# A change to a kernel

A Trainium2 kernel in raw Bass. Each change is traced through the code before it is run; then its result is given, and at the end why.

## The inputs

From the reference program:

~~~python
D_MODEL = 1024
BATCH = 1
SEQ = 512
DEPTH = 1
DEC_BATCH = 8
DEC_SEQ = 16
PAST_LEN = 1024
CHUNK = 64
CONV_W = 4
LRU_WIDTH = 1024
LRU_HEADS = 8
LRU_BLOCK = LRU_WIDTH // LRU_HEADS
LRU_C = 8.0
D_INNER = 2 * D_MODEL
SSD_HEAD_DIM = 64
SSD_HEADS = D_INNER // SSD_HEAD_DIM
SSD_GROUPS = 4
HEADS_PER_GROUP = SSD_HEADS // SSD_GROUPS
D_STATE = 128
SSD_CONV_DIM = D_INNER + 2 * SSD_GROUPS * D_STATE
N_BRANCH = 2
FFN_DIM = 2816
EPS = 1e-6
IN_COLS = 2 * LRU_WIDTH + D_INNER + SSD_CONV_DIM + SSD_HEADS + N_BRANCH * D_MODEL
kernel_name = 'hybrid_rglru_ssd_macaron_stream_step'
~~~

The reference program's inputs, by name, type and shape:

~~~text
x_prompt: float32 [1, 512, 1024]
x_sample: float32 [8, 16, 1024]
state_lru_conv: float32 [1, 8, 3, 1024]
state_lru_h: float32 [1, 8, 1024]
state_ssd_conv: float32 [1, 8, 3, 3072]
state_ssd_h: float32 [1, 8, 32, 64, 128]
norm_ffn1_g: float32 [1, 1024]
ffn1_w_up: float32 [1, 1024, 5632]
ffn1_w_down: float32 [1, 2816, 1024]
norm_mix_g: float32 [1, 1024]
w_in: float32 [1, 1024, 9248]
b_gate: float32 [1, 2048]
lru_conv_w: float32 [1, 4, 1024]
lru_conv_b: float32 [1, 1024]
lru_w_rg: float32 [1, 8, 128, 128]
lru_b_rg: float32 [1, 1024]
lru_w_ig: float32 [1, 8, 128, 128]
lru_b_ig: float32 [1, 1024]
lru_lambda: float32 [1, 1024]
ssd_conv_w: float32 [1, 4, 3072]
ssd_conv_b: float32 [1, 3072]
ssd_dt_bias: float32 [1, 32]
ssd_A_log: float32 [1, 32]
ssd_D: float32 [1, 32]
ssd_norm_g: float32 [1, 2048]
w_br_lru: float32 [1, 1024, 1024]
w_br_ssd: float32 [1, 2048, 1024]
w_out: float32 [1, 1024, 1024]
norm_ffn2_g: float32 [1, 1024]
ffn2_w_up: float32 [1, 1024, 5632]
ffn2_w_down: float32 [1, 2816, 1024]
norm_final_g: float32 [1024]
~~~

## The kernel

This version passes the check below. Parts that the changes do not touch are left out, as marked.

~~~python
from contextlib import ExitStack
import concourse.bass as bass
from concourse import mybir
F32 = mybir.dt.float32
F32R = mybir.dt.float32r
ACT = mybir.ActivationFunctionType
ALU = mybir.AluOpType
P = 128
D_MODEL = 1024
SEQ, DEC_B, DEC_L = 512, 8, 16
TOK = SEQ + DEC_B * DEC_L
HALF = TOK // 2
KT = D_MODEL // P
NT = TOK // P
# ... lines 15 to 17 left out
GROUPS, HPG = 4, 8
PAIRS = HPG // 2
D_INNER = 2048
CONV_TILES = KT + 24
COL_GATE, COL_Z, COL_XBC, COL_DT, COL_MIX = 1024, 2048, 4096, 7168, 7200
HIST = 3
EXT_P = HIST + SEQ
EXT = EXT_P + DEC_B * (HIST + DEC_L)
TAIL = HIST * (1 + DEC_B)
# ... lines 27 to 29 left out
UP_UNITS = [2 * n for n in FFN_GROUPS]
FFN_UNITS = sum(UP_UNITS) + 8 * len(FFN_GROUPS)
PRE_OUTS = 2 + 2 * NT
# ... lines 33 to 42 stand in the diff
U_END, O_FIN = U_FFN2 + FFN_UNITS, O_FFN2 + FFN_UNITS
V_SCW, V_SCB, V_LCB = 0, 96, 120
V_LCW, V_BR, V_BI, V_LAM, V_NF1, V_NMIX, V_NF2, V_SNG, V_BG = (128 + x for x in (0, 32, 40, 48, 56, 64, 72, 80, 96))
V_SET1 = 112
def norm_index(kind):
    return {"ffn1": 0, "mix": 1, "grp": 2, "ffn2": 2 + GROUPS}[kind]
SQ_FFN1, SQ_MIX, SQ_GRP, SQ_FFN2 = 0, KT, 2 * KT, 2 * KT + GROUPS * PAIRS
# ... lines 50 to 58 left out
SP, SP_GRP = 7, 4 * 7 + 6
DT_V, DT_A = 16, 8
N_PARAMS, N_CONST = 17, 18
SEMAPHORES = """const xin0 xin1 xin2 xin3 xin4 params w_in0 w_in1 w_hi_done w_lo_done out_ready out_free
# ... lines 63 to 69 stand in the diff
def halves(ap):
    return ap.rearrange("p (h c) -> p h c", h=2)
def sampled(ap):
    return ap.rearrange("p (b c) -> p b c", b=DEC_B)
def layer(nc, x_prompt, x_sample, state_lru_conv, state_lru_h, state_ssd_conv, state_ssd_h,
# ... lines 75 to 77 left out
          w_br_lru, w_br_ssd, w_out, norm_ffn2_g, ffn2_w_up, ffn2_w_down, norm_final_g,
# ... lines 79 to 81 left out
    with ctx:
        def sb(stack, name, shape, dt=F32):
            return stack.enter_context(nc.sbuf_tensor(name, shape, dt))
        s = {n: ctx.enter_context(nc.semaphore(n)) for n in SEMAPHORES}
        resid = sb(ctx, "resid", [P, KT, TOK])
        act_hi = sb(ctx, "act_hi", [P, KT, TOK], F32R)
        act_lo = sb(ctx, "act_lo", [P, KT, TOK], F32R)
# ... lines 89 to 108 left out
        rtmp = sb(ctx, "rtmp", [P, TOK])
# ... lines 110 to 116 left out
        with ExitStack() as sc:
            h_hi = sb(sc, "h_hi", [P, 8, TOK], F32R)
            h_lo = sb(sc, "h_lo", [P, 8, TOK], F32R)
            ff_t = sb(sc, "ff_t", [P, TOK])
            ff_a = sb(sc, "ff_a", [P, TOK])
            ff_h = sb(sc, "ff_h", [P, TOK])
            tail_rows = sb(sc, "tail_rows", [TAIL, CONV_TILES * P])
            htail_rows = sb(sc, "htail_rows", [1 + DEC_B, D_MODEL])
            g_fin = sb(sc, "g_fin", [P, D_MODEL])
            y_out = sb(sc, "y_out", [P, 2, D_MODEL])
            fin = sb(sc, "fin", [P, 8, NT])
        y_sq = squares[:, :, 0:512]
        mix = ExitStack()
        acc_ssd = sb(mix, "acc_ssd", [P, KT, TOK])
# ... lines 131 to 137 stand in the diff
        with ExitStack() as sc:
            w_gates = sb(sc, "w_gates", [P, 2, P])
            xc, t_r, t_i, l_a, l_t2, l_a2, l_u, g_2, g_q, g_t, h_seq = (
                sb(sc, n, [P, TOK]) for n in
# ... lines 142 to 156 left out
        xf = sb(mix, "xf", [P, PAIRS + 2, TOK])
        sz = sb(mix, "sz", [P, PAIRS, TOK])
# ... lines 159 to 173 left out
        with ExitStack() as sc:
            yn_hi = sb(sc, "yn_hi", [P, PAIRS, TOK], F32R)
            yn_lo = sb(sc, "yn_lo", [P, PAIRS, TOK], F32R)
        mix.close()
        pu = [ctx.enter_context(nc.psum_tensor(f"pu{i}", [P, 2, 512], F32)) for i in range(2)]
# ... lines 179 to 184 stand in the diff
            return pu[o % 2][:, :, 0:HALF]
        FFNS = ((U_FFN1, O_FFN1, 0, ffn1_w_up[0], ffn1_w_down[0]),
                (U_FFN2, O_FFN2, 22, ffn2_w_up[0], ffn2_w_down[0]))
        W_IN = w_in[0]
# ... lines 189 to 191 left out
        def ffn_plan(u, o, ci):
            for gi, n in enumerate(FFN_GROUPS):
# ... lines 194 to 197 left out
        def _(sp):
            def load(k, base, per, i, src, nk=KT, wide=False):
                side = (base + k) % 2
                if not (isinstance(i, int) and base + per * i + k < 2):
                    sp.wait_ge(s["w_lo_done"], per * i + (base + k - 1))
                dst = w_raw[:, side, 0:nk, :]
                if wide:
                    dst = w_raw[:, side, :, :].rearrange("p (k two) c -> p k (two c)", two=2)
                sp.dma_start(dst, src).then_inc(s[f"w_in{side}"], 16)
            def cols(w, c, k0=0, nk=KT, width=P):
                return w[k0 * P:(k0 + nk) * P, bass.ds(c, width)].rearrange("(k p) c -> p k c", p=P)
            def load_ffn(u, o, ci, w_up, w_down, first):
                tile0 = 0
                for gi, n, uu, _, _, ud, _ in ffn_plan(u, o, ci):
# ... lines 212 to 219 left out
                    with sp.Fori(0, KT // 2) as i:
                        for k in range(2):
                            load(k, ud, 2, i, cols(w_down, i * (2 * P) + k * P, tile0, n), n)
                    tile0 += n
            for t in range(NT):
                src = x_prompt[0, t * P:(t + 1) * P, :] if t < NT - 1 else x_sample.rearrange("b l d -> (b l) d")
                sp.dma_start(x_rows[:, t, :], src).then_inc(s[f"xin{t}"], 16)
            load_ffn(*FFNS[0], True)
            with sp.Fori(0, KT) as j:
                for k in range(2):
                    load(k, U_LRU, 2, j, cols(W_IN, j * P + k * COL_GATE))
            load(0, U_DT, 1, 0, cols(W_IN, COL_DT))
            with sp.Fori(0, GROUPS) as g:
                for k in range(PAIRS):
                    load(k, U_GRP, GRP_UNITS, g, cols(W_IN, g * 512 + (COL_XBC + k * P)))
# ... lines 235 to 249 stand in the diff
            load_ffn(*FFNS[1], False)
            for t in range(NT):
                sp.wait_ge(s["out_free"], O_FIN + t + 1)
                dst = y_prompt[0, t * P:(t + 1) * P, :] if t < NT - 1 else y_sample.rearrange("b l d -> (b l) d")
                sp.dma_start(dst, y_out[:, t % 2, :]).then_inc(s["y_dma"], 16)
                if t < NT - 1:
                    sp.wait_ge(s["y_dma"], 16 * (t + 1))
            sp.wait_ge(s["y_dma"], 16 * NT)
        @block.gpsimd
        def _(pool):
# ... lines 260 to 287 left out
            pool.wait_ge(s["out_free"], O_LRU)
            pool.dma_start(x_spill, resid[:, :, :].rearrange("p k t -> p (k t)")).then_inc(s["spill"], 16)
            pool.memset(ext[:, 0:HIST], 0.0).then_inc(s["hist_in"], 1)
            pool.memset(acc_ssd[:, 0, :], 0.0).then_inc(s["htail_in"], 1)
            pool.memset(acc_ssd[:, 1:KT, :], 0.0).then_inc(s["acc_zero"], 1)
            def history(n, c):
                pool.wait_ge(s["conv"], n * 7 + 1)
                dst = ext[:, EXT_P:EXT].rearrange("p (b c) -> p b c", b=DEC_B)[:, :, 0:HIST]
                src = hist[:, bass.ds(c, 1), :].rearrange("p o (b w) -> p (o b) w", b=DEC_B)
                pool.tensor_copy(dst, src).then_inc(s["hist_in"], 1)
            def last_rows(n, c):
                pool.wait_ge(s["ext_in"], n * 3 + 3)
                dst = tail[:, bass.ds(c, 1), :].rearrange("p o w -> p (o w)")
                pool.tensor_copy(dst[:, 0:HIST], ext[:, SEQ:EXT_P]).then_inc(s["tail_in"], 1)
                src = ext[:, EXT_P:EXT].rearrange("p (b c) -> p b c", b=DEC_B)[:, :, DEC_L:DEC_L + HIST]
                pool.tensor_copy(dst[:, HIST:TAIL].rearrange("p (b w) -> p b w", b=DEC_B), src).then_inc(s["tail_in"], 1)
                pool.wait_ge(s["tail_in"], n * 2 + 2)
            with pool.Fori(0, KT) as j:
                pool.wait_ge(s["gates_mm"], j + 1)
                pool.dma_start(w_gates[:, 0, :], lru_w_rg[0, bass.ds(j, 1)].rearrange("o i j -> i (o j)")).then_inc(s["wg_in"], 16)
                pool.dma_start(w_gates[:, 1, :], lru_w_ig[0, bass.ds(j, 1)].rearrange("o i j -> i (o j)")).then_inc(s["wg_in"], 16)
# ... lines 309 to 313 left out
                pool.tensor_copy(dst[:, 1:1 + DEC_B], h_seq[:, SEQ + DEC_L - 1:TOK:DEC_L]).then_inc(s["htail_in"], 1)
# ... lines 315 to 318 left out
            with pool.Fori(0, GROUPS) as g:
                pool.wait_ge(s["out_free"], g * GRP_OUTS + O_GRP)
                pool.dma_start(e_g[:, :], e_spill[bass.ds(g * HPG, HPG), :]).then_inc(s["eg_in"], 16)
                with nc.allow_non_contiguous_dma(reason="one number per head"):
                    pool.dma_start(d_g[:, :], ssd_D[0, bass.ds(g * HPG, HPG)].rearrange("(h o) -> h o", o=1)).then_inc(s["eg_in"], 16)
                pool.memset(ht[:, :, :], 0.0).then_inc(s["ht_zero"], 1)
                def load_state(qq):
                    for a in range(2):
                        pool.dma_start(h0[:, a, :, :], h_src[bass.ds(g * PAIRS + (2 * qq + a), 1)].rearrange(
                            "o r b n -> r (o b) n")).then_inc(s["h0_in"], 16)
# ... lines 329 to 334 left out
                for t in range(NT):
# ... lines 336 to 338 left out
                    for part, dst in ((da_hr, m_hi), (da_lo, m_lo)):
                        col = part[:, t, bass.ds(g * HPG, HPG)]
                        if part is da_hr:
                            col = col.bitcast(F32)
                        pool.tensor_tensor(dst[:, :, :], col.unsqueeze(2).to_broadcast([P, HPG, P]), le,
# ... lines 344 to 347 left out
                                   ALU.mult).then_inc(s["bseq"], 1)
                pool.wait_ge(s["hs_out"], g * 64 + 32)
# ... lines 350 to 355 stand in the diff
            pool.dma_start(lru_conv_p[0, 0], tail_rows[0:HIST, 0:D_MODEL]).then_inc(s["tails_out"], 16)
            pool.dma_start(ssd_conv_p[0, 0], tail_rows[0:HIST, D_MODEL:]).then_inc(s["tails_out"], 16)
            pool.dma_start(lru_conv_s[0].rearrange("b w c -> (b w) c"), tail_rows[HIST:TAIL, 0:D_MODEL]).then_inc(s["tails_out"], 16)
            pool.dma_start(ssd_conv_s[0].rearrange("b w c -> (b w) c"), tail_rows[HIST:TAIL, D_MODEL:]).then_inc(s["tails_out"], 16)
            pool.dma_start(lru_h_p[0], htail_rows[0:1, :]).then_inc(s["tails_out"], 16)
            pool.dma_start(lru_h_s[0], htail_rows[1:1 + DEC_B, :]).then_inc(s["tails_out"], 16)
            pool.dma_start(g_fin[:, :], norm_final_g.rearrange("(o d) -> o d", o=1).to_broadcast([P, D_MODEL])).then_inc(s["gfin"], 16)
# ... lines 363 to 365 left out
        def _(pe):
            def open_out(o):
                if not (isinstance(o, int) and o < 2):
                    pe.wait_ge(s["out_free"], o - 1)
            def products(dst, side, tiles, hi, lo, ready=None):
                n, at, ins = 3 * len(tiles), 0, None
                for k, c in tiles:
                    if ready:
                        ready(k)
                    for w, a in ((w_hi, hi), (w_hi, lo), (w_lo, hi)):
                        for h in range(2):
                            ins = pe.matmul(dst[:, h, :], w[:, side, c, :], a[:, k, h * HALF:(h + 1) * HALF],
                                            start=(at == 0), stop=(at == n - 1))
                        at += 1
                ins.then_inc(s["out_ready"], 1)
            def unit(ub, ob, per_u, per_o, i, hi, lo, nk=KT, ready=None):
                pe.wait_ge(s["w_lo_done"], i * per_u + (ub + 1))
                open_out(i * per_o + ob)
                products(out(ob), ub % 2, [(t, t) for t in range(nk)], hi, lo, ready)
# ... lines 385 to 392 left out
            def ffn(u, o, ci, sq0):
                norm_sum(sq0, KT)
                def cut(k):
                    pe.wait_ge(s["xl_done"], sq0 + (k + 1))
                for gi, n, uu, ou, cc, ud, od in ffn_plan(u, o, ci):
                    with pe.Fori(0, n) as i:
                        for k in range(2):
                            unit(uu + k, ou + k, 2, 2, i, act_hi, act_lo,
                                 ready=cut if gi == 0 and k == 0 else None)
# ... lines 402 to 431 left out
            with pe.Fori(0, KT) as j:
                for k in range(2):
                    unit(U_LRU + k, O_LRU + k, 2, 2, j, act_hi, act_lo,
                         ready=(lambda t: pe.wait_ge(s["xl_done"], SQ_MIX + t + 1)) if k == 0 else None)
# ... lines 436 to 457 left out
            with pe.Fori(0, GROUPS) as g:
                def grp_unit(k, nk=KT):
                    unit(U_GRP + k, O_GRP + k, GRP_UNITS, GRP_OUTS, g, act_hi, act_lo)
                def sv(t, step):
                    pe.wait_ge(s["ssd_v"], g * SV_GRP + (SV * t + step))
                def scores(t):
                    tile = slice(t * P, (t + 1) * P)
                    if t == 0:
                        pe.wait_ge(s["xb_out"], g * 6 + 6)
# ... lines 467 to 479 left out
                    else:
                        pe.wait_ge(s["hp_cp"], g + 1)
# ... lines 482 to 487 left out
                def inner(t):
# ... lines 489 to 493 left out
                    ins.then_inc(s["ssd_p"], 1)
                    for q in range(PAIRS):
# ... lines 496 to 501 stand in the diff
                for q in range(PAIRS):
                    c = q * (DEC_B + 1)
                    pe.matmul(pn[1][:, 0, c:c + DEC_B], sel[:, q, :], e_g[:, SEQ + DEC_L - 1:TOK:DEC_L],
                              start=True, stop=True)
# ... lines 506 to 514 stand in the diff
                    for q in range(PAIRS):
                        ins = pe.matmul(pn[0][:, 1, q * P:(q + 1) * P],
                                        ht[:, 2 * q:2 * q + 2, :].rearrange("n a b -> n (a b)"),
                                        xf[:, PAIRS + 1, t * P:(t + 1) * P], start=True, stop=True)
# ... lines 519 to 525 left out
                ins.then_inc(s["hp_mm"], 1)
                scores(NT - 1)
                inner(NT - 1)
                pe.wait_ge(s["bseq"], g + 1)
# ... lines 530 to 543 stand in the diff
                                            xf[:, PAIRS + 1, c:c + DEC_L], start=True, stop=True)
# ... lines 545 to 551 stand in the diff
                            ins = pe.matmul(pu[o % 2][:, b, :], xdd[:, 2 * q:2 * q + 2, :].rearrange("p h d -> p (h d)"),
# ... lines 553 to 572 stand in the diff
                         ready=(lambda t: pe.wait_ge(s["ml_done"], t + 1)) if k == 0 else None)
            for a in range(4):
                o = O_TAIL + a
# ... lines 576 to 585 left out
            pe.wait_ge(s["out_free"], O_FIN)
# ... lines 587 to 593 left out
        def _(act):
            def cut_weights(u, per, i):
                side = u % 2
                act.wait_ge(s[f"w_in{side}"], i * (8 * per) + 16 * (u // 2 + 1))
                act.activation(w_hi[:, side, :, :], w_raw[:, side, :, :], ACT.Copy).then_inc(s["w_hi_done"], 1)
            def take(u, o, per_u, per_o, i, ahead=True):
                act.wait_ge(s["out_ready"], i * per_o + (o + 1))
                if ahead:
                    cut_weights(u + 2, per_u, i)
            def norm(n, sq0, src, count, scale, ready):
                for k in range(count):
                    ready(k)
                    if k >= 2:
                        act.wait_ge(s["sq_summed"], sq0 + (k - 1))
                    act.activation(squares[:, k % 2, :], src[:, k, :], ACT.Square).then_inc(s["sq_done"], 1)
                act.wait_ge(s["sq_summed"], sq0 + count)
                act.activation(halves(rtmp[:, :]), pn[0][:, :, 0:HALF], ACT.Ln, scale=scale,
                               bias=eps_col[:, 0:1]).then_inc(s["rs_act"], 1)
                act.wait_ge(s["rs_act"], n * 2 + 1)
                act.activation(rstd[:, :], rtmp[:, :], ACT.Exp, scale=-0.5).then_inc(s["rs_act"], 1)
# ... lines 614 to 617 left out
            def ffn(u, o, ci, n_norm, sq0, final):
                norm(n_norm, sq0, resid, KT, 1.0 / D_MODEL, lambda k: act.wait_ge(s["out_free"], o))
                norm_cut(sq0, KT, act_hi)
                for gi, n, uu, ou, cc, ud, od in ffn_plan(u, o, ci):
                    with act.Fori(0, n) as i:
                        take(uu, ou, 2, 2, i)
                        act.activation(halves(ff_t[:, :]), out(ou), ACT.Tanh, scale=0.5).then_inc(s["ff_th"], 1)
                        take(uu + 1, ou + 1, 2, 2, i)
                        act.wait_ge(s["out_free"], i * 2 + (ou + 2))
                        act.activation(feature_tile(h_hi, i), ff_h[:, :], ACT.Copy).then_inc(s["ff_hi"], 1)
# ... lines 628 to 638 left out
            for src, t, r in rows:
                act.dma_start(vec_rows[r:r + src.shape[0], t, :], src).then_inc(s["params"], 16)
            act.dma_start(hist_rows[:, 0:D_MODEL], state_lru_conv[0].rearrange("b w c -> (b w) c")).then_inc(s["params"], 16)
            act.dma_start(hist_rows[:, D_MODEL:], state_ssd_conv[0].rearrange("b w c -> (b w) c")).then_inc(s["params"], 16)
# ... lines 643 to 654 left out
            act.activation(lam_t[:, 1, :], lam_t[:, 0, :], ACT.Exp, scale=-1.0).then_inc(s["start_a"], 1)
# ... lines 656 to 658 left out
            norm(1, SQ_MIX, resid, KT, 1.0 / D_MODEL, lambda k: act.wait_ge(s["out_free"], O_LRU))
            norm_cut(SQ_MIX, KT, act_hi)
            def to_ext(o, per_o, i, n):
                act.wait_ge(s["hist_in"], n + 2)
                act.activation(ext[:, HIST:HIST + HALF], pu[o % 2][:, 0, 0:HALF], ACT.Copy).then_inc(s["ext_in"], 1)
                act.activation(ext[:, HIST + HALF:EXT_P], pu[o % 2][:, 1, 0:SEQ - HALF], ACT.Copy).then_inc(s["ext_in"], 1)
                act.activation(ext[:, EXT_P:EXT].rearrange("p (b c) -> p b c", b=DEC_B)[:, :, HIST:],
                               sampled(pu[o % 2][:, 1, SEQ - HALF:HALF]), ACT.Copy).then_inc(s["ext_in"], 1)
            with act.Fori(0, KT) as j:
# ... lines 668 to 674 left out
                act.activation(halves(g_2[:, :]), out(O_LRU + 1), ACT.Square).then_inc(s["lru_a"], 1)
                act.wait_ge(s["gates_mm"], j + 2)
                act.activation(halves(t_r[:, :]), pn[0][:, :, 0:HALF], ACT.Tanh, scale=0.5,
                               bias=v(j + V_BR)).then_inc(s["lru_a"], 1)
                act.activation(halves(t_i[:, :]), pn[1][:, :, 0:HALF], ACT.Tanh, scale=0.5,
                               bias=v(j + V_BI)).then_inc(s["lru_a"], 1)
                lv(LV_Q)
                act.activation(g_t[:, :], g_q[:, :], ACT.Tanh, scale=GELU_C).then_inc(s["lru_a"], 1)
                lv(LV_LA)
                act.activation(l_a[:, :], t_r[:, :], ACT.Exp).then_inc(s["lru_a"], 1)
                act.activation(l_t2[:, :], t_r[:, :], ACT.Tanh).then_inc(s["lru_a"], 1)
# ... lines 686 to 688 left out
                act.activation(l_u[:, :], l_t2[:, :], ACT.Sqrt, scale=-1.0).then_inc(s["lru_a"], 1)
            take(U_DT, O_DT, 1, 1, 0)
            act.wait_ge(s["out_free"], O_DT + 1)
            act.activation(dt_e[:, :], dt_x[:, :], ACT.Abs).then_inc(s["dt_a"], 1)
            act.wait_ge(s["dt_a"], 1)
            act.activation(dt_e[:, :], dt_e[:, :], ACT.Exp, scale=-1.0).then_inc(s["dt_a"], 1)
# ... lines 695 to 699 left out
            act.wait_ge(s["dt_v"], 14)
            act.activation(da_hr[:, :, :], da_col[:, :, :], ACT.Copy).then_inc(s["dt_a"], 1)
            act.wait_ge(s["dt_p"], 2)
# ... lines 703 to 752 stand in the diff
                    take(U_OUT + k, O_OUT + k, 2, 2, i)
            ffn(U_FFN2, O_FFN2, 22, 2 + GROUPS, SQ_FFN2, True)
# ... lines 755 to 763 left out
        def _(dve):
            def stt(dst, a, scalar, b, op0, op1):
                return dve.scalar_tensor_tensor(out=dst, in0=a, scalar=scalar, in1=b, op0=op0, op1=op1)
            def cut_weights(u, per, i):
                side = u % 2
                dve.wait_ge(s["w_hi_done"], i * per + (u + 1))
                dve.tensor_tensor(w_lo[:, side, :, :], w_raw[:, side, :, :], w_hi[:, side, :, :].bitcast(F32),
                                  ALU.subtract).then_inc(s["w_lo_done"], 1)
            def take(u, o, per_u, per_o, i, ahead=True):
                if ahead:
                    cut_weights(u + 2, per_u, i)
                dve.wait_ge(s["out_ready"], i * per_o + (o + 1))
            def norm(n, sq0, src, count, scale, gain, hi, lo):
                dve.wait_ge(s["rs_act"], n * 2 + 2)
                var, r, t = rvar[:, :], rstd[:, :], rtmp[:, :]
                steps = [lambda: dve.tensor_scalar(halves(var), pn[0][:, :, 0:HALF], scale, EPS, ALU.mult, ALU.add),
                         lambda: dve.tensor_tensor(t, var, r, ALU.mult),
                         lambda: dve.tensor_tensor(t, t, r, ALU.mult),
                         lambda: dve.tensor_scalar(t, t, -0.5, 1.5, ALU.mult, ALU.add),
                         lambda: dve.tensor_tensor(r, r, t, ALU.mult)]
                for j, step in enumerate(steps):
                    step().then_inc(s["rs_step"], 1)
                    dve.wait_ge(s["rs_step"], n * 5 + (j + 1))
                def rest(k):
                    dve.wait_ge(s["xh_done"], sq0 + (k + 1))
                    dve.tensor_tensor(lo[:, k, :], squares[:, k % 2, :], hi[:, k, :].bitcast(F32),
                                      ALU.subtract).then_inc(s["xl_done"], 1)
                for k in range(count):
                    if k >= 2:
                        rest(k - 2)
                        dve.wait_ge(s["xl_done"], sq0 + (k - 1))
                    stt(squares[:, k % 2, :], src[:, k, :], v(gain(k)), r, ALU.mult, ALU.mult).then_inc(s["xn_done"], 1)
                for k in range(count - 2, count):
                    rest(k)
            def ffn(u, o, ci, n_norm, sq0, gain, final):
                norm(n_norm, sq0, resid, KT, 1.0 / D_MODEL, lambda k: gain + k, act_hi, act_lo)
                for gi, n, uu, ou, cc, ud, od in ffn_plan(u, o, ci):
                    with dve.Fori(0, n) as i:
                        take(uu, ou, 2, 2, i)
                        dve.wait_ge(s["ff_th"], i + (cc + 1))
                        stt(halves(ff_a[:, :]), halves(ff_t[:, :]), 1.0, out(ou), ALU.add, ALU.mult).then_inc(s["out_free"], 1)
                        take(uu + 1, ou + 1, 2, 2, i)
                        dve.wait_ge(s["out_free"], i * 2 + (ou + 1))
                        dve.tensor_tensor(halves(ff_h[:, :]), halves(ff_a[:, :]), out(ou + 1), ALU.mult).then_inc(s["out_free"], 1)
# ... lines 808 to 834 left out
            dve.tensor_copy(hist[:, :, :].rearrange("p (b c) w -> p b (c w)", b=2), pu[0][:, :, 0:384]).then_inc(s["out_free"], 1)
            dve.wait_ge(s["out_ready"], 2 * NT + 2)
            chained("start_v", 0, dve.tensor_copy(vec[:, :], pu[1][:, 0, 0:240]), 1)
            dve.tensor_copy(h0_lru[:, :, :].rearrange("p k b -> p (k b)"), pu[1][:, 1, 0:KT * DEC_B]).then_inc(s["out_free"], 1)
# ... lines 839 to 855 left out
            def convolve(dst, n, per_o, i, o, w, step, bias):
                dve.wait_ge(s["ext_in"], n * 3 + 3)
                es_ = ext[:, EXT_P:EXT].rearrange("p (b c) -> p b c", b=DEC_B)
                dp, ds = dst[:, 0:SEQ], sampled(dst[:, SEQ:TOK])
                dve.tensor_scalar(dp, ext[:, 0:SEQ], v(w), v(bias), ALU.mult, ALU.add).then_inc(s["out_free"], 1)
# ... lines 861 to 869 left out
            with dve.Fori(0, KT) as j:
# ... lines 871 to 887 left out
                stt(halves(g_t[:, :]), halves(g_t[:, :]), 1.0, out(O_LRU + 1), ALU.add, ALU.mult).then_inc(s["out_free"], 1)
# ... lines 889 to 901 left out
                dve.wait_ge(s["out_free"], j * 2 + (O_LRU + 2))
                done(stt(feature_tile(resid, j), g_t[:, :], 0.5, h_seq[:, :], ALU.mult, ALU.mult))
            take(U_DT, O_DT, 1, 1, 0)
            dve.tensor_scalar(halves(dt_x[:, :]), out(O_DT)[0:HEADS], head_vec[:, 0:1], None, ALU.add).then_inc(s["out_free"], 1)
# ... lines 906 to 925 left out
            with dve.Fori(0, GROUPS) as g:
# ... lines 927 to 931 left out
                    dve.wait_ge(s["ssd_a"], g * (SA * NT) + (SA * t + step))
                def sv(t, step):
# ... lines 934 to 939 stand in the diff
                    convolve(xf[:, k, :], g * 6 + (KT + k), GRP_OUTS, g, O_GRP + k, c + V_SCW, 24, c + V_SCB)
                    dve.wait_ge(s["xb_th"], g * 6 + (k + 1))
# ... lines 942 to 947 stand in the diff
                    sa(t, SA_BT)
                    done(dve.tensor_tensor(cbm[:, :], pn[0][:, 1, P:2 * P], le_mask[:, t // (NT - 1), :], ALU.mult))
                    x_tok = pn[0][:, 0, :].rearrange("p (h d) -> p h d", h=HPG)
                    done(dve.tensor_tensor(xd[:, :, :], x_tok, per_head(dt_col[:, t, bass.ds(g * HPG, HPG)]), ALU.mult))
                    done(dve.tensor_tensor(xdd[:, :, :], x_tok, per_head(dd_col[:, t, bass.ds(g * HPG, HPG)]), ALU.mult))
# ... lines 953 to 967 stand in the diff
                            for a in range(2):
                                q = 2 * qq + a
                                dec = eq[:, q * (DEC_B + 1):q * (DEC_B + 1) + DEC_B]
# ... lines 971 to 981 stand in the diff
                    done(dve.tensor_tensor(yv, pn[0][:, 1, :], es, ALU.mult))
                    sv(t, SV_T1)
                    done(dve.tensor_tensor(yv, yv, pn[0][:, 0, :], ALU.add))
                    sv(t, SV_T2)
                    for q in range(PAIRS):
                        c = q * (DEC_B + 1) + DEC_B
                        ins = stt(xf[:, q, tile], xf[:, q, tile], eq[:, c:c + 1], y_t[:, q, :], ALU.mult, ALU.add)
                    done(ins)
                    if t < NT - 1:
                        done(dve.tensor_tensor(ht[:, :, :], ht[:, :, :], per_head(e_tot[:, t, bass.ds(g * HPG, HPG)]), ALU.mult))
# ... lines 992 to 994 left out
                        done(dve.tensor_tensor(hv, hv, pn[1][:, 1, :], ALU.add))
                    if t == NT - 2:
                        dve.wait_ge(s["hp_mm"], g + 1)
                        dve.tensor_copy(hp_rows[:, :, :].rearrange("p q n -> p (q n)"), pn[1][:, 1, :]).then_inc(s["hp_cp"], 1)
# ... lines 999 to 1032 stand in the diff
                dve.tensor_tensor(act_lo[:, k, :], resid[:, k, :], act_hi[:, k, :].bitcast(F32), ALU.subtract).then_inc(s["ml_done"], 1)
            dve.wait_ge(s["reload"], 16)
            dve.wait_ge(s["ml_done"], KT)
            with dve.Fori(0, KT // 2) as i:
                for k in range(2):
                    take(U_OUT + k, O_OUT + k, 2, 2, i)
                    stt(halves(feature_tile(resid, i * 2 + k)), out(O_OUT + k), 0.5,
                        halves(feature_tile(x_res, i * 2 + k)), ALU.mult, ALU.add).then_inc(s["out_free"], 1)
            for a in range(5):
                o = O_TAIL + a
                dve.wait_ge(s["out_ready"], o + 1)
                dst, rows_ = (tail_rows[:, a * D_MODEL:(a + 1) * D_MODEL], TAIL) if a < 4 else (htail_rows[:, :], 1 + DEC_B)
                dve.tensor_copy(dst.rearrange("p (b c) -> p b c", b=2), pu[o % 2][0:rows_, :, :]).then_inc(s["out_free"], 1)
            ffn(U_FFN2, O_FFN2, 22, 2 + GROUPS, SQ_FFN2, V_NF2, True)
            dve.wait_ge(s["gfin"], 16)
            for t in range(NT):
# ... lines 1049 to 1059 left out
                stt(y_out[:, t % 2, :].rearrange("p (b c) -> p b c", b=2), pu[(O_FIN + t) % 2][:, :, :], f[5],
                    g_fin[:, :].rearrange("p (b c) -> p b c", b=2), ALU.mult, ALU.mult).then_inc(s["out_free"], 1)
# ... lines 1062 to 1085 left out
~~~

## The check

Each version is built for the chip and then run in the instruction-level simulator with its race detector on. The run must end, and the outputs must be finite and agree with the reference within bounds. A version can fail by a data race, a semaphore race, a deadlock, NaN or inf, wrong values, a read of memory that it has not written, or a refusal by the build. The simulator fills memory that was never written with NaN and refuses most reads of bytes that still belong to an earlier tile.

## Change 1, to the kernel above

~~~diff
--- before.py
+++ after.py
@@ -33,10 +33,15 @@
 U_FFN1, O_FFN1 = 0, PRE_OUTS
 U_LRU, O_LRU = U_FFN1 + FFN_UNITS, O_FFN1 + FFN_UNITS
 U_DT, O_DT = U_LRU + 2 * KT, O_LRU + 2 * KT
-GRP_UNITS, GRP_OUTS = 14, 26
+GRP_UNITS, GRP_OUTS = 18, 30
+UG_Z, UG_MIX, UG_BR = 6, 10, 14
+OG_Z = 6
+OG_MIX = (10, 15, 20, 21)
+OG_OLD, OG_NEW = (11, 16), (13, 18)
+OG_BR = 22
 U_GRP, O_GRP = U_DT + 1, O_DT + 1
 U_MRG, O_MRG = U_GRP + GROUPS * GRP_UNITS, O_GRP + GROUPS * GRP_OUTS
-U_OUT, O_OUT = U_MRG + 3 * KT, O_MRG + 3 * KT
+U_OUT, O_OUT = U_MRG + KT, O_MRG + KT
 O_TAIL = O_OUT + KT
 TAIL_OUTS = 5
 U_FFN2, O_FFN2 = U_OUT + KT, O_TAIL + TAIL_OUTS
@@ -63,7 +68,7 @@
 sq_done sq_summed rs_act rs_step xn_done xh_done xl_done ff_th ff_hi ff_lo start_v start_a
 hist_in ext_in conv tail_in wg_in gates_mm lru_v lru_a htail_in spill e_out eg_in
 dt_v dt_a dt_p gtr xb_th xb_out z_th z_out eq_mm eq_cp m_built ht_zero ssd_p ssd_a ssd_v bseq
-h0_in hs_step hs_out hp_mm hp_cp hp_out yz acc_zero mg_a mg_v yl_hi_done yl_lo_done
+h0_in hs_step hs_out hp_mm hp_cp hp_out yz acc_zero gate_th gate_out gate_in0 gate_in1 mg_b mg_v yl_hi_done yl_lo_done
 mh_done ml_done reload tails_out gfin fin_a fin_v y_dma""".split()
 def feature_tile(buf, i):
     return buf[:, bass.ds(i, 1), :].rearrange("p o n -> p (o n)")
@@ -131,7 +136,8 @@
         with ExitStack() as mrg:
             yl_hi = sb(mrg, "yl_hi", [P, KT, TOK], F32R)
             yl_lo = sb(mrg, "yl_lo", [P, KT, TOK], F32R)
-            m_t, m_a, m_b = (sb(mrg, n, [P, TOK]) for n in ("m_t", "m_a", "m_b"))
+            gates = sb(mrg, "gates", [P, 2, 2 * TOK])
+            m_a, m_b = (sb(mrg, n, [P, TOK]) for n in ("m_a", "m_b"))
         with ExitStack() as ob:
             x_res = sb(ob, "x_res", [P, KT, TOK])
         ext = sb(mix, "ext", [P, EXT])
@@ -179,6 +185,8 @@
         pn = [ctx.enter_context(nc.psum_tensor(f"pn{i}", [P, 2, 512], F32)) for i in range(2)]
         x_spill = nc.dram_tensor("x_spill", [P, KT * TOK], F32, kind="Internal").ap()
         e_spill = nc.dram_tensor("e_spill", [HEADS, TOK], F32, kind="Internal").ap()
+        gate_spill = nc.dram_tensor("gate_spill", [KT, P, 2 * TOK], F32, kind="Internal").ap()
+        gate_buf = (rtmp[:, :], ext[:, HIST:HIST + TOK], ext[:, HIST:HIST + TOK], rtmp[:, :])
         def v(col, n=1):
             return vec[:, bass.ds(col, n)]
         def out(o):
@@ -235,15 +243,21 @@
                 for k in range(2):
                     load(4 + k, U_GRP, GRP_UNITS, g, cols(W_IN, g * P + (COL_XBC + D_INNER + k * 512)))
                 for k in range(PAIRS):
-                    load(6 + k, U_GRP, GRP_UNITS, g, cols(W_IN, g * 512 + (COL_Z + k * P)))
+                    load(UG_Z + k, U_GRP, GRP_UNITS, g, cols(W_IN, g * 512 + (COL_Z + k * P)))
+                for f in range(4):
+                    m, kind = divmod(f, 2)
+                    load(UG_MIX + f, U_GRP, GRP_UNITS, g, cols(W_IN, g * 256 + (COL_MIX + kind * D_MODEL + m * P)))
                 for r in range(4):
                     src = w_br_ssd[0][bass.ds(g * 512, 512), 256 * r:256 * (r + 1)].rearrange("(k p) c -> p k c", p=P)
-                    load(10 + r, U_GRP, GRP_UNITS, g, src, wide=True)
+                    load(UG_BR + r, U_GRP, GRP_UNITS, g, src, wide=True)
+            sp.wait_ge(s["gate_out"], GROUPS * 64)
             with sp.Fori(1, KT // 2 + 1) as i1:
                 for m in range(2):
-                    load(3 * m, U_MRG - 6, 6, i1, cols(W_IN, i1 * 256 + (COL_MIX - 256 + m * P)))
-                    load(3 * m + 1, U_MRG - 6, 6, i1, cols(W_IN, i1 * 256 + (COL_MIX + D_MODEL - 256 + m * P)))
-                    load(3 * m + 2, U_MRG - 6, 6, i1, cols(w_br_lru[0], i1 * 256 + (m * P - 256)))
+                    load(m, U_MRG - 2, 2, i1, cols(w_br_lru[0], i1 * 256 + (m * P - 256)))
+                for m in range(2):
+                    sp.wait_ge(s["mg_v"], i1 * 2 + (m - 1))
+                    sp.dma_start(gates[:, m, :], gate_spill[bass.ds(i1 * 2 + (m - 2), 1)].rearrange(
+                        "o p t -> p (o t)")).then_inc(s[f"gate_in{m}"], 16)
             with sp.Fori(0, KT // 2) as i:
                 for k in range(2):
                     load(k, U_OUT, 2, i, cols(w_out[0], i * 256 + k * P))
@@ -350,6 +364,7 @@
                 load_state(1)
                 pool.wait_ge(s["hs_out"], g * 64 + 64)
                 pool.wait_ge(s["hp_out"], g * 16 + 16)
+                pool.wait_ge(s["gate_out"], g * 64 + 48)
             pool.wait_ge(s["out_free"], O_OUT)
             pool.dma_start(x_res[:, :, :].rearrange("p k t -> p (k t)"), x_spill).then_inc(s["reload"], 16)
             pool.wait_ge(s["out_free"], O_TAIL + TAIL_OUTS)
@@ -496,6 +511,8 @@
                         ins = pe.matmul(pn[1][:, 0, q * P:(q + 1) * P], sel[:, q, :], e_g[:, t * P:(t + 1) * P],
                                         start=True, stop=True)
                     ins.then_inc(s["ssd_p"], 1)
+                def gate_unit(f):
+                    unit(U_GRP + UG_MIX + f, O_GRP + OG_MIX[f], GRP_UNITS, GRP_OUTS, g, act_hi, act_lo)
                 for k in range(PAIRS + 2):
                     grp_unit(k)
                 pe.wait_ge(s["eg_in"], g * 32 + 32)
@@ -506,9 +523,13 @@
                     ins = pe.matmul(pn[1][:, 0, c + DEC_B:c + DEC_B + 1], sel[:, q, :], d_g[:, :],
                                     start=True, stop=True)
                 ins.then_inc(s["eq_mm"], 1)
+                grp_unit(UG_Z)
                 for t in range(NT - 1):
                     scores(t)
-                    grp_unit(PAIRS + 2 + t)
+                    if t < NT - 2:
+                        grp_unit(UG_Z + t + 1)
+                    else:
+                        gate_unit(0)
                     inner(t)
                     if t == 0:
                         pe.wait_ge(s["ht_zero"], g + 1)
@@ -530,14 +551,14 @@
                 for qq in range(2):
                     pe.wait_ge(s["h0_in"], g * 64 + 32 * (qq + 1))
                     for a in range(2):
-                        o = O_GRP + 10 + 4 * qq + a
+                        o = O_GRP + OG_OLD[qq] + a
                         open_out(g * GRP_OUTS + o)
                         for b in range(DEC_B):
                             ins = pe.transpose(pu[o % 2][:, b // 4, (b % 4) * P:(b % 4 + 1) * P], h0[:, a, b, :], ident[:, :])
                         ins.then_inc(s["out_ready"], 1)
                     for a in range(2):
                         q = 2 * qq + a
-                        pe.wait_ge(s["out_free"], g * GRP_OUTS + (O_GRP + 10 + 4 * qq + a + 1))
+                        pe.wait_ge(s["out_free"], g * GRP_OUTS + (O_GRP + OG_OLD[qq] + a + 1))
                         for b in range(DEC_B):
                             c = SEQ + b * DEC_L
                             ins = pe.matmul(pn[0][:, 1, q * P + b * DEC_L:q * P + (b + 1) * DEC_L], h0_t[:, a, b, :],
@@ -545,7 +566,7 @@
                     if qq == 1:
                         ins.then_inc(s["ssd_p"], 1)
                     for a in range(2):
-                        o = O_GRP + 12 + 4 * qq + a
+                        o = O_GRP + OG_NEW[qq] + a
                         open_out(g * GRP_OUTS + o)
                         q = 2 * qq + a
                         for b in range(2):
@@ -553,20 +574,21 @@
                                             b_seq[:, 4 * b:4 * b + 4, :].rearrange("p b n -> p (b n)"),
                                             start=True, stop=True)
                         ins.then_inc(s["out_ready"], 1)
+                    gate_unit(1 + qq)
                 norm_sum(g * PAIRS + SQ_GRP, PAIRS)
-                pe.wait_ge(s["xl_done"], g * PAIRS + (SQ_GRP + PAIRS))
+                gate_unit(3)
                 for r in range(4):
-                    pe.wait_ge(s["w_lo_done"], g * GRP_UNITS + (U_GRP + 10 + r + 1))
+                    pe.wait_ge(s["w_lo_done"], g * GRP_UNITS + (U_GRP + UG_BR + r + 1))
                     for m in range(2):
-                        o = O_GRP + 18 + 2 * r + m
+                        o = O_GRP + OG_BR + 2 * r + m
                         open_out(g * GRP_OUTS + o)
-                        products(out(o), (U_GRP + 10 + r) % 2, [(k, 2 * k + m) for k in range(PAIRS)], yn_hi, yn_lo)
+                        products(out(o), (U_GRP + UG_BR + r) % 2, [(k, 2 * k + m) for k in range(PAIRS)], yn_hi, yn_lo,
+                                 ready=(lambda k: pe.wait_ge(s["xl_done"], g * PAIRS + (SQ_GRP + k + 1)))
+                                 if r == 0 and m == 0 else None)
             with pe.Fori(0, KT // 2) as i:
                 for m in range(2):
-                    for k in range(2):
-                        unit(U_MRG + 3 * m + k, O_MRG + 3 * m + k, 6, 6, i, act_hi, act_lo)
-                    pe.wait_ge(s["yl_lo_done"], KT)
-                    unit(U_MRG + 3 * m + 2, O_MRG + 3 * m + 2, 6, 6, i, yl_hi, yl_lo)
+                    unit(U_MRG + m, O_MRG + m, 2, 2, i, yl_hi, yl_lo,
+                         ready=(lambda t: pe.wait_ge(s["yl_lo_done"], t + 1)) if m == 0 else None)
             with pe.Fori(0, KT // 2) as i:
                 for k in range(2):
                     unit(U_OUT + k, O_OUT + k, 2, 2, i, act_hi, act_lo,
@@ -703,50 +725,76 @@
             act.activation(dd_col[:, :, :].rearrange("p t h -> p (t h)"), pn[1][:, 0, 0:NT * HEADS], ACT.Exp).then_inc(s["dt_a"], 1)
             act.activation(e_tot[:, :, :].rearrange("p t h -> p (t h)"), pn[1][:, 1, 0:(NT - 1) * HEADS], ACT.Exp).then_inc(s["dt_a"], 1)
             with act.Fori(0, GROUPS) as g:
+                def silu_z(q):
+                    k = UG_Z + q
+                    take(U_GRP + k, O_GRP + k, GRP_UNITS, GRP_OUTS, g)
+                    act.wait_ge(s["out_free"], g * GRP_OUTS + (O_GRP + k))
+                    act.activation(halves(rtmp[:, :]), out(O_GRP + k), ACT.Tanh, scale=0.5).then_inc(s["z_th"], 1)
+                def gate(f):
+                    m, kind = divmod(f, 2)
+                    o = O_GRP + OG_MIX[f]
+                    take(U_GRP + UG_MIX + f, o, GRP_UNITS, GRP_OUTS, g)
+                    act.wait_ge(s["out_free"], g * GRP_OUTS + o)
+                    if f > 0:
+                        act.wait_ge(s["gate_out"], g * 64 + 16 * f)
+                    act.activation(halves(gate_buf[f]), out(o), ACT.Tanh, scale=0.5,
+                                   bias=v(g * 2 + (V_BG + kind * KT + m))).then_inc(s["gate_th"], 1)
+                def gate_store(f):
+                    m, kind = divmod(f, 2)
+                    act.wait_ge(s["out_free"], g * GRP_OUTS + (O_GRP + OG_MIX[f] + 1))
+                    act.dma_start(gate_spill[bass.ds(g * 2 + m, 1), :, kind * TOK:(kind + 1) * TOK].rearrange(
+                        "o p t -> p (o t)"), gate_buf[f]).then_inc(s["gate_out"], 16)
                 for k in range(PAIRS + 2):
                     take(U_GRP + k, O_GRP + k, GRP_UNITS, GRP_OUTS, g)
                     to_ext(O_GRP + k, GRP_OUTS, g, g * 6 + (KT + k))
                     act.wait_ge(s["conv"], g * 42 + (7 * (KT + k + 1) + 1))
                     act.activation(rtmp[:, :], xf[:, k, :], ACT.Tanh).then_inc(s["xb_th"], 1)
+                act.wait_ge(s["xb_out"], g * 6 + 6)
+                silu_z(0)
                 for t in range(NT):
                     act.wait_ge(s["ssd_p"], g * SP_GRP + (SP * t + SP_CB))
                     act.activation(b_tok[:, :], pn[0][:, 1, 0:P], ACT.Copy).then_inc(s["ssd_a"], 1)
                     act.wait_ge(s["ssd_p"], g * SP_GRP + (SP * t + SP_SEG))
                     act.activation(lmat[:, :, :].rearrange("p (b h) l -> p b (h l)", b=2), pn[1][:, :, :],
                                    ACT.Exp).then_inc(s["ssd_a"], 1)
-                    if t < NT - 1:
-                        k = PAIRS + 2 + t
-                        take(U_GRP + k, O_GRP + k, GRP_UNITS, GRP_OUTS, g)
-                        act.activation(halves(rtmp[:, :]), out(O_GRP + k), ACT.Tanh, scale=0.5).then_inc(s["z_th"], 1)
+                    if t < NT - 2:
+                        silu_z(t + 1)
+                    elif t == NT - 2:
+                        gate(0)
                     act.wait_ge(s["ssd_p"], g * SP_GRP + (SP * t + SP_E))
                     act.activation(es, pn[1][:, 0, :], ACT.Copy).then_inc(s["ssd_a"], 1)
                     if t == NT - 2:
+                        gate_store(0)
                         act.wait_ge(s["hp_cp"], g + 1)
                         act.dma_start(hp_dst[:, bass.ds(g * PAIRS, PAIRS), :], hp_rows[:, :, :]).then_inc(s["hp_out"], 16)
                 for qq in range(2):
                     for a in range(2):
-                        act.wait_ge(s["out_free"], g * GRP_OUTS + (O_GRP + 12 + 4 * qq + a + 1))
+                        act.wait_ge(s["out_free"], g * GRP_OUTS + (O_GRP + OG_NEW[qq] + a + 1))
                         act.dma_start(h_dst[bass.ds(g * PAIRS + (2 * qq + a), 1)].rearrange("o r b n -> r (o b) n"),
                                       h0[:, a, :, :]).then_inc(s["hs_out"], 16)
-                norm(g + 2, g * PAIRS + SQ_GRP, xf, PAIRS, 0.25 / 512,
-                     lambda k: act.wait_ge(s["yz"], g * PAIRS + (k + 1)))
+                    if qq == 0:
+                        gate(1)
+                        gate_store(1)
+                def squared(k):
+                    act.wait_ge(s["yz"], g * PAIRS + (k + 1))
+                    if k == 2:
+                        gate(2)
+                        gate_store(2)
+                norm(g + 2, g * PAIRS + SQ_GRP, xf, PAIRS, 0.25 / 512, squared)
                 norm_cut(g * PAIRS + SQ_GRP, PAIRS, yn_hi)
+                gate(3)
+                gate_store(3)
                 for r in range(4):
-                    take(U_GRP + 10 + r, O_GRP + 18 + 2 * r + 1, GRP_UNITS, GRP_OUTS, g)
+                    take(U_GRP + UG_BR + r, O_GRP + OG_BR + 2 * r + 1, GRP_UNITS, GRP_OUTS, g)
+                act.wait_ge(s["gate_out"], g * 64 + 64)
             act.wait_ge(s["out_free"], O_MRG)
             for k in range(KT):
                 act.activation(yl_hi[:, k, :], resid[:, k, :], ACT.Copy).then_inc(s["yl_hi_done"], 1)
             with act.Fori(0, KT // 2) as i:
                 for m in range(2):
-                    for k, col in enumerate((V_BG, V_BG + KT)):
-                        take(U_MRG + 3 * m + k, O_MRG + 3 * m + k, 6, 6, i)
-                        act.activation(halves(m_t[:, :]), out(O_MRG + 3 * m + k), ACT.Tanh, scale=0.5,
-                                       bias=v(i * 2 + (col + m))).then_inc(s["mg_a"], 1)
-                        if k == 0:
-                            act.wait_ge(s["out_free"], i * 6 + (O_MRG + 3 * m + 1))
-                    take(U_MRG + 3 * m + 2, O_MRG + 3 * m + 2, 6, 6, i)
+                    take(U_MRG + m, O_MRG + m, 2, 2, i)
             for k in range(KT):
-                act.wait_ge(s["mg_v"], KT + 1)
+                act.wait_ge(s["mg_v"], k + 3)
                 act.activation(act_hi[:, k, :], resid[:, k, :], ACT.Copy).then_inc(s["mh_done"], 1)
             with act.Fori(0, KT // 2) as i:
                 for k in range(2):
@@ -934,6 +982,15 @@
                     dve.wait_ge(s["ssd_v"], g * SV_GRP + (SV * t + step))
                 def per_head(ap):
                     return ap.unsqueeze(2).to_broadcast([P, HPG, HD])
+                def silu_z(q):
+                    k = UG_Z + q
+                    take(U_GRP + k, O_GRP + k, GRP_UNITS, GRP_OUTS, g)
+                    dve.wait_ge(s["z_th"], g * PAIRS + (q + 1))
+                    stt(halves(sz[:, q, :]), halves(rtmp[:, :]), 1.0, out(O_GRP + k), ALU.add, ALU.mult).then_inc(s["out_free"], 1)
+                def gate(f):
+                    take(U_GRP + UG_MIX + f, O_GRP + OG_MIX[f], GRP_UNITS, GRP_OUTS, g)
+                    dve.wait_ge(s["gate_th"], g * 4 + (f + 1))
+                    dve.tensor_scalar(gate_buf[f], gate_buf[f], 1.0, None, ALU.add).then_inc(s["out_free"], 1)
                 for k in range(PAIRS + 2):
                     take(U_GRP + k, O_GRP + k, GRP_UNITS, GRP_OUTS, g)
                     c = g * PAIRS + k if k < PAIRS else g + (16 + 4 * (k - PAIRS))
@@ -942,6 +999,7 @@
                     stt(xf[:, k, :], rtmp[:, :], 1.0, xf[:, k, :], ALU.add, ALU.mult).then_inc(s["xb_out"], 1)
                 dve.wait_ge(s["eq_mm"], g + 1)
                 dve.tensor_copy(eq[:, :], pn[1][:, 0, 0:PAIRS * (DEC_B + 1)]).then_inc(s["eq_cp"], 1)
+                silu_z(0)
                 for t in range(NT):
                     tile = slice(t * P, (t + 1) * P)
                     sp_(t, SP_CB)
@@ -953,15 +1011,14 @@
                     sa(t, SA_L)
                     sv(t, SV_CBM)
                     done(dve.tensor_tensor(lmat[:, :, :], lmat[:, :, :], cbm[:, :].unsqueeze(1).to_broadcast([P, HPG, P]), ALU.mult))
-                    if t < NT - 1:
-                        k = PAIRS + 2 + t
-                        take(U_GRP + k, O_GRP + k, GRP_UNITS, GRP_OUTS, g)
-                        dve.wait_ge(s["z_th"], g * PAIRS + (t + 1))
-                        stt(halves(sz[:, t, :]), halves(rtmp[:, :]), 1.0, out(O_GRP + k), ALU.add, ALU.mult).then_inc(s["out_free"], 1)
+                    if t < NT - 2:
+                        silu_z(t + 1)
+                    elif t == NT - 2:
+                        gate(0)
                     else:
                         for qq in range(2):
                             for a in range(2):
-                                o = O_GRP + 10 + 4 * qq + a
+                                o = O_GRP + OG_OLD[qq] + a
                                 dve.wait_ge(s["out_ready"], g * GRP_OUTS + (o + 1))
                                 dve.tensor_copy(h0_t[:, a, :, :].rearrange("p (c b) n -> p c (b n)", c=2),
                                                 pu[o % 2][:, :, :]).then_inc(s["out_free"], 1)
@@ -971,11 +1028,13 @@
                                 dve.tensor_tensor(h0[:, a, :, :], h0[:, a, :, :],
                                                   dec.unsqueeze(2).to_broadcast([P, DEC_B, NS]), ALU.mult).then_inc(s["hs_step"], 1)
                             for a in range(2):
-                                o = O_GRP + 12 + 4 * qq + a
+                                o = O_GRP + OG_NEW[qq] + a
                                 dve.wait_ge(s["out_ready"], g * GRP_OUTS + (o + 1))
                                 dve.wait_ge(s["hs_step"], g * 4 + (2 * qq + a + 1))
                                 hv = h0[:, a, :, :].rearrange("p (c b) n -> p c (b n)", c=2)
                                 dve.tensor_tensor(hv, hv, pu[o % 2][:, :, :], ALU.add).then_inc(s["out_free"], 1)
+                            if qq == 0:
+                                gate(1)
                     sp_(t, SP_YO)
                     sa(t, SA_ES)
                     yv = y_t.rearrange("p q l -> p (q l)")
@@ -999,34 +1058,33 @@
                 sv(NT - 1, SV_Y)
                 for q in range(PAIRS):
                     dve.tensor_tensor(xf[:, q, :], xf[:, q, :], sz[:, q, :], ALU.mult).then_inc(s["yz"], 1)
+                gate(2)
                 norm(g + 2, g * PAIRS + SQ_GRP, xf, PAIRS, 0.25 / 512, lambda k: g * PAIRS + (V_SNG + k), yn_hi, yn_lo)
+                gate(3)
                 dve.wait_ge(s["acc_zero"], 1)
                 for r in range(4):
                     for m in range(2):
-                        o = O_GRP + 18 + 2 * r + m
+                        o = O_GRP + OG_BR + 2 * r + m
                         if m == 1:
-                            cut_weights(U_GRP + 12 + r, GRP_UNITS, g)
+                            cut_weights(U_GRP + UG_BR + 2 + r, GRP_UNITS, g)
                         dve.wait_ge(s["out_ready"], g * GRP_OUTS + (o + 1))
                         acc = halves(acc_ssd[:, 2 * r + m, :])
                         dve.tensor_tensor(acc, acc, out(o), ALU.add).then_inc(s["out_free"], 1)
+            for k in range(2):
+                dve.memset(m_a[:, k:k + 1], 0.0).then_inc(s["mg_v"], 1)
             for k in range(KT):
                 dve.wait_ge(s["yl_hi_done"], k + 1)
                 dve.tensor_tensor(yl_lo[:, k, :], resid[:, k, :], yl_hi[:, k, :].bitcast(F32), ALU.subtract).then_inc(s["yl_lo_done"], 1)
             dve.wait_ge(s["yl_lo_done"], KT)
-            dve.memset(m_a[:, 0:1], 0.0).then_inc(s["mg_v"], 1)
             with dve.Fori(0, KT // 2) as i:
                 for m in range(2):
-                    take(U_MRG + 3 * m, O_MRG + 3 * m, 6, 6, i)
-                    dve.wait_ge(s["mg_a"], i * 4 + (2 * m + 1))
-                    dve.wait_ge(s["mg_v"], i * 2 + (m + 1))
-                    dve.tensor_scalar(m_a[:, :], m_t[:, :], 1.0, None, ALU.add).then_inc(s["out_free"], 1)
-                    take(U_MRG + 3 * m + 1, O_MRG + 3 * m + 1, 6, 6, i)
-                    dve.wait_ge(s["mg_a"], i * 4 + (2 * m + 2))
-                    stt(m_b[:, :], m_t[:, :], 1.0, feature_tile(acc_ssd, i * 2 + m), ALU.add, ALU.mult).then_inc(s["out_free"], 1)
-                    take(U_MRG + 3 * m + 2, O_MRG + 3 * m + 2, 6, 6, i)
-                    dve.wait_ge(s["out_free"], i * 6 + (O_MRG + 3 * m + 2))
-                    dve.tensor_tensor(halves(m_a[:, :]), halves(m_a[:, :]), out(O_MRG + 3 * m + 2), ALU.mult).then_inc(s["out_free"], 1)
-                    dve.wait_ge(s["out_free"], i * 6 + (O_MRG + 3 * m + 3))
+                    dve.wait_ge(s[f"gate_in{m}"], i * 16 + 16)
+                    dve.wait_ge(s["mg_v"], i * 2 + (m + 2))
+                    dve.tensor_tensor(m_b[:, :], gates[:, m, TOK:], feature_tile(acc_ssd, i * 2 + m), ALU.mult).then_inc(s["mg_b"], 1)
+                    take(U_MRG + m, O_MRG + m, 2, 2, i)
+                    dve.tensor_tensor(halves(m_a[:, :]), halves(gates[:, m, 0:TOK]), out(O_MRG + m), ALU.mult).then_inc(s["out_free"], 1)
+                    dve.wait_ge(s["out_free"], i * 2 + (O_MRG + m + 1))
+                    dve.wait_ge(s["mg_b"], i * 2 + (m + 1))
                     dve.tensor_tensor(feature_tile(resid, i * 2 + m), m_a[:, :], m_b[:, :], ALU.add).then_inc(s["mg_v"], 1)
             for k in range(KT):
                 dve.wait_ge(s["mh_done"], k + 1)
~~~

### Trace

1. The diff, in order.
- Constants: GRP_UNITS 14→18, GRP_OUTS 26→30, new UG_/OG_ offsets, merge shrinks from 3*KT to KT units.
- Semaphores: mg_a leaves; gate_th, gate_out, gate_in0, gate_in1, mg_b arrive.
- SBUF: m_t leaves, `gates` [P, 2, 1280] arrives, m_a and m_b move. DRAM: `gate_spill`. `gate_buf` aliases rtmp, ext, ext, rtmp.
- SP: mix weights load per group; merge loads one weight per tile plus a gate tile.
- Pool: one wait on gate_out.
- PE: z units start earlier; gate units 0 to 3 inserted; xl_done waits per k.
- ACT and DVE: silu_z, gate, gate_store; merge rewritten.

2. Numbering. Units per group: x 0-5, z 6-9, mix 10-13, branch 14-17, 18 in all. Outs: x 0-5, z 6-9, gate0 10, old 11-12, new 13-14, gate1 15, old 16-17, new 18-19, gate2 20, gate3 21, branch 22-29, 30 in all. PE issues them in that order: z0 before the t loop, z1 to z3 at t=0 to 2, gate0 at t=3 (NT=5), gate1 after qq=0, gate2 after qq=1, gate3 after norm_sum. Both counts are even, so the parity of weight side and `pu` holds across g. No gap.

3. Does the weight pipeline stay in order? ACT and DVE take units 6, 7, 8, 9, 10, 11, 12, 13, then 14 on, each cutting u+2. PE unit 12 needs the cut made in gate(0); unit 13 that of gate(1); unit 14 that of gate(2); unit 15 that of gate(3). ACT cuts only after out_ready of u, so the side is free. DVE then waits w_hi_done. Consistent.

4. Can gate waits deadlock? Gate0: PE opens out 10 at out_free 9 (z2 freed at t=1); ACT waits out_free 10, given by silu_z(3) at t=2. Gate1: PE opens 15 at 14; ACT waits 15 after new outs 13 and 14 are freed. PE opening 17 needs 16, which DVE gate(1) gives before qq=1. Gate2: PE issues it before norm_sum; ACT reaches it inside `squared(2)` after two squares; DVE reaches it after the yz products, before norm. Out 20 opens at 19. Gate3: PE opens 21 at 20, and ACT reaches it after norm_cut, which asks nothing of gate3. All progress.

5. rtmp. `silu_z(0)` waits out_free, and before it stands `act.wait_ge(s["xb_out"], g * 6 + 6)`, so DVE has read the last x tanh. Later z tanhs wait out_free of the preceding z. Gate0 waits out_free 10. Its store is finished before norm writes rtmp, as gate(1) waits gate_out g*64+16. Gate3 follows norm_cut, hence DVE's rs steps, and the group ends with gate_out g*64+64. Closed.

6. ext. The slice is columns 3 to 642 of 667, in bounds, and leaves the zeroed columns 0-2 alone. Does Pool's next history write hit a store being read? `pool.wait_ge(s["gate_out"], g * 64 + 48)` covers gates 1 and 2. Could gate1 overwrite ext before Pool's last_rows of x tile 5? last_rows ends in a tail_in wait. Its call in the group is in left-out lines, placed ahead of the printed t loop that builds m_hi; that call point is not visible. If it stands there, m_built and ssd_p carry the order to ACT.

7. gate_out counts. Each gate(f) for f>0 waits 16*f before its tanh, and the group end waits 64, so only one store is in flight. A DMA's partial increments, which the Trainium skill's DMA page warns of for two in flight, cannot mix. Waits at 48 and 256 are exact.

8. gate_th is g*4+f+1, z_th is g*4+q+1, one incrementing engine each. DVE adds 1.0 in place after gate_th; the store waits the matching out_free. Bias column: tile 2g+m, plus kind*8, as the earlier merge used. Weight columns g*256+m*128+kind*1024 agree. kind 0 lands in 0:TOK and multiplies the LRU branch; kind 1 multiplies acc_ssd. Values are kept.

9. Merge. mg_v starts at 2 from two memsets. SP waits 1, 2, then 3, 4, and for i1=4 7, 8. Slot m of trip 1 needs the add of trip 0 slot m, mg_v 3 or 4: exact. The add itself waits out_free and mg_b, so both reads of `gates` are over. m_b at i=0 waits 2, then 3; at i=3, m=1 waits 9: previous add done. ACT waits k+3, the add of tile k. PE waits yl_lo_done per t on m=0, which covers all eight.

10. SP order in merge. Loads of trip i+2 stand behind gate loads of trip i+1, which need mg_v 2i+2, reached before DVE's take of trip i. The U_OUT load stands behind mg_v 8, reached after trip 2. The gate_out wait of 256 stands before unit U_MRG's load, while ACT's gate_store(3) precedes its branch takes. No cycle.

11. Space. acc_ssd 20480 plus yl 40960, gates 10240, m_a and m_b 5120 makes 76800 bytes. The FFN scope at the same base holds 40960+7680+16384+4096+4096+8192+160 = 81568. The peak does not grow.

12. Aliasing. The merge tail now reaches offset 56320 past acc_ssd instead of 48640. Could `gates` or m_a fall on h0 or hp_rows while the last ACT store still reads them? Only Pool prints waits on hs_out and hp_out. PE reads are over by the last out_ready. The addresses are in left-out lines, so no overlap is shown.

13. Products: the first branch product waits xl_done for every k; later ones follow in order. DRAM reads of gate_spill follow gate_out 256. Operands are SBUF or one PSUM input, all legal.

14. Weighing. No fault is established. The riskiest new access is the reuse of ext as a gate buffer, closed by the gate_out wait at 48 for history. The residual doubt is the merge region over unseen addresses with stores in flight. The forecast is a pass.

Verdict before the run: it passes the check (chance of passing: 73 in 100).

### Result

The version passed the check.

## Why change 1 passed

A near version failed with a semaphore race:

~~~text
SemaphoreRace: DVE (I-8042) waits for semaphore $163 gate_in >= 16, which can be met by SP (I-436) (incremented it to 16) and also by SP (I-442) (incremented it to 32): on hardware the wait may pass after either.
~~~

From that version to this one:

~~~diff
--- before.py
+++ after.py
@@ -69,5 +69,5 @@
 hist_in ext_in conv tail_in wg_in gates_mm lru_v lru_a htail_in spill e_out eg_in
 dt_v dt_a dt_p gtr xb_th xb_out z_th z_out eq_mm eq_cp m_built ht_zero ssd_p ssd_a ssd_v bseq
-h0_in hs_step hs_out hp_mm hp_cp hp_out yz acc_zero gate_th gate_out gate_in mg_b mg_v yl_hi_done yl_lo_done
+h0_in hs_step hs_out hp_mm hp_cp hp_out yz acc_zero gate_th gate_out gate_in0 gate_in1 mg_b mg_v yl_hi_done yl_lo_done
 mh_done ml_done reload tails_out gfin fin_a fin_v y_dma""".split()
 def feature_tile(buf, i):
@@ -258,5 +258,5 @@
                     sp.wait_ge(s["mg_v"], i1 * 2 + (m - 1))
                     sp.dma_start(gates[:, m, :], gate_spill[bass.ds(i1 * 2 + (m - 2), 1)].rearrange(
-                        "o p t -> p (o t)")).then_inc(s["gate_in"], 16)
+                        "o p t -> p (o t)")).then_inc(s[f"gate_in{m}"], 16)
             with sp.Fori(0, KT // 2) as i:
                 for k in range(2):
@@ -1079,5 +1079,5 @@
             with dve.Fori(0, KT // 2) as i:
                 for m in range(2):
-                    dve.wait_ge(s["gate_in"], i * 32 + 16 * (m + 1))
+                    dve.wait_ge(s[f"gate_in{m}"], i * 16 + 16)
                     dve.wait_ge(s["mg_v"], i * 2 + (m + 2))
                     dve.tensor_tensor(m_b[:, :], gates[:, m, TOK:], feature_tile(acc_ssd, i * 2 + m), ALU.mult).then_inc(s["mg_b"], 1)
~~~

The easiest place to break is the gate reload in the merge. SP issues `gates[:, 0, :]` behind `mg_v` 1 and `gates[:, 1, :]` behind `mg_v` 2. The two DVE memsets already give both values, so both DMAs can be in flight together.

The near version counted both on `gate_in`. Its first DVE wait, `i * 32 + 16 * (m + 1)`, is 16. The message says that I-436 or I-442 can meet it; by the code these are likely the loads of slot 0 and slot 1. DVE could then multiply `gates[:, 0, TOK:]` before slot 0 has landed.

This version increments `s[f"gate_in{m}"]` and waits for `i * 16 + 16`. On `gate_in0` the second load needs `mg_v` 3. That value comes from the add of tile 0, which DVE issues after its wait for `gate_in0` 16. On `gate_in1` the second load needs 4, given by the add of tile 1. So each semaphore has one DMA in flight.

The deciding rule is in the message and in the Trainium skill's DMA page: two DMAs in flight on one semaphore can fill each other's count, so an in-flight slot that is waited for alone needs its own. That page reports stale data on trn2 from this pattern. Neither version's chip behaviour was run.

The trace in hindsight. The forecast was right. Step 9 came nearest: its `mg_v` counts 1, 2, 3, 4, 7 and 8 recount correctly and order the reuse of each slot. No step asked which load could meet a `gate_in0` or `gate_in1` wait; step 7 made that check only for `gate_out`.

Step 10 is false in "need mg_v 2i+2, reached before DVE's take of trip i". The gate loads of trip i+1 need 2i+3 and 2i+4, which the adds of trip i give. There is still no cycle, because the weights of trip i+1 stand only behind the gate loads of trip i, which need 2i+1 and 2i+2.

Steps 6 and 12 rested on left-out lines. The pass settles both doubts for the simulator only.

To carry over. When a change prefetches into two slots, check for every wait on a DMA count that each DMA on that semaphore which the wait does not count is ordered after the wait, or after the increments that the wait counted.
